# A change to a kernel

A Trainium2 kernel in Tile. Each change is traced through the code before it is run; then its result is given, and at the end why.

## The inputs

From the reference program:

~~~python
D_MODEL = 1024
BATCH = 1
SEQ = 2048
DEPTH = 1
F32 = jnp.float32
HEAD_DIM = 128
GDN_HEADS = 4
GDN_WIDTH = GDN_HEADS * HEAD_DIM
ATTN_Q_HEADS = 4
ATTN_KV_HEADS = 2
ATTN_WIDTH = ATTN_Q_HEADS * HEAD_DIM
ATTN_KV_WIDTH = ATTN_KV_HEADS * HEAD_DIM
MIX_WIDTH = GDN_WIDTH + ATTN_WIDTH
IN_SPLITS = (GDN_WIDTH, GDN_WIDTH, GDN_WIDTH, GDN_WIDTH, 4 * GDN_HEADS, ATTN_WIDTH, ATTN_KV_WIDTH, ATTN_KV_WIDTH)
IN_COLS = sum(IN_SPLITS)
CONV_K = 5
CHUNK = 64
Q_BLOCK = 128
GRID_W = 64
ROPE_THETA = 10000.0
N_GROUPS = 4
EXPERTS_PER_GROUP = 8
N_EXPERTS = N_GROUPS * EXPERTS_PER_GROUP
TOP_K_IN_GROUP = 2
D_EXPERT = 256
MOE_BLOCK = 128
ALPHA = (2.0 * DEPTH) ** 0.25
BETA = (8.0 * DEPTH) ** -0.25
LN_EPS = 1e-5
RMS_EPS = 1e-6
kernel_name = 'hybrid_gdn_axialgqa_hmoe_block'
_drawn_inputs = setup_inputs
def setup_inputs(seed: int = 0) -> dict:
    key = jax.random.key(seed)
    ks = jax.random.split(key, 24)
    L = DEPTH
    nrm = lambda k, shape, scale: jax.random.normal(k, shape, F32) * scale
    gain = lambda k, shape: 1.0 + 0.02 * jax.random.normal(k, shape, F32)
    dt = jnp.exp(jax.random.uniform(ks[6], (L, 2, GDN_HEADS), F32, math.log(1e-3), math.log(1e-1)))
    return {
        'x': nrm(ks[0], (BATCH, SEQ, D_MODEL), 1.0),
        'c': nrm(ks[1], (BATCH, D_MODEL), 1.0),
        'w_ada': nrm(ks[2], (L, D_MODEL, 6 * D_MODEL), 0.5 * D_MODEL ** -0.5),
        'b_ada': nrm(ks[3], (L, 6 * D_MODEL), 0.02),
        'w_in': nrm(ks[4], (L, D_MODEL, IN_COLS), D_MODEL ** -0.5),
        'conv_w': nrm(ks[5], (L, CONV_K, 3 * GDN_WIDTH), CONV_K ** -0.5),
        'a_log': jnp.log(jax.random.uniform(ks[7], (L, 2, GDN_HEADS), F32, 1.0, 16.0)),
        'dt_bias': dt + jnp.log(-jnp.expm1(-dt)),
        'gdn_norm_g': gain(ks[8], (L, HEAD_DIM)),
        'q_norm_g': gain(ks[9], (L, HEAD_DIM)),
        'k_norm_g': gain(ks[10], (L, HEAD_DIM)),
        'attn_norm_g': gain(ks[11], (L, ATTN_WIDTH)),
        'w_out': nrm(ks[12], (L, MIX_WIDTH, D_MODEL), BETA * MIX_WIDTH ** -0.5),
        'ln1_g': gain(ks[13], (L, D_MODEL)),
        'ln1_b': nrm(ks[14], (L, D_MODEL), 0.02),
        'w_group': nrm(ks[15], (L, D_MODEL, N_GROUPS), D_MODEL ** -0.5),
        'b_group': nrm(ks[16], (L, N_GROUPS), 0.01),
        'w_router': nrm(ks[17], (L, D_MODEL, N_EXPERTS), D_MODEL ** -0.5),
        'b_router': nrm(ks[18], (L, N_EXPERTS), 0.01),
        'w1': nrm(ks[19], (L, N_EXPERTS, D_MODEL, D_EXPERT), D_MODEL ** -0.5),
        'w3': nrm(ks[20], (L, N_EXPERTS, D_MODEL, D_EXPERT), D_MODEL ** -0.5),
        'w2': nrm(ks[21], (L, N_EXPERTS, D_EXPERT, D_MODEL), BETA * D_EXPERT ** -0.5),
        'ln2_g': gain(ks[22], (L, D_MODEL)),
        'ln2_b': nrm(ks[23], (L, D_MODEL), 0.02),
    }
def setup_inputs(seed=0):
    import zlib
    import numpy as np
    out = dict(_drawn_inputs(seed))
    spreads = {}
    factors = {'b_ada': 4.116,
     'a_log': 3.795,
     'gdn_norm_g': 200.0,
     'q_norm_g': 8.0,
     'k_norm_g': 8.0,
     'attn_norm_g': 131.4,
     'ln1_b': 7.681,
     'b_group': 200.0,
     'b_router': 200.0,
     'ln2_g': 22.048,
     'ln2_b': 22.997,
     'ln1_g': 7.616,
     'w_group': 3.601,
     'w_router': 3.422,
     'w1': 3.207,
     'w3': 2.997,
     'w2': 2.998}
    for name, (base, spread) in spreads.items():
        noise = np.random.default_rng([zlib.crc32(name.encode()), seed]).standard_normal(out[name].shape)
        drawn = base * np.exp(spread * noise) if base else spread * noise
        out[name] = jnp.asarray(drawn.astype(out[name].dtype))
    for name, factor in factors.items():
        out[name] = (out[name] * factor).astype(out[name].dtype)
    return out
~~~

## The kernel

This version passes the check below. Parts that the changes do not touch are left out, as marked.

~~~python
from contextlib import ExitStack
import numpy as np
import concourse.bacc as bacc
import concourse.bass as bass
import concourse.tile as tile
from concourse import mybir
from concourse.bass_utils import run_bass_kernel_spmd
F32 = mybir.dt.float32
F32R = mybir.dt.float32r
I32 = mybir.dt.int32
AF = mybir.ActivationFunctionType
OP = mybir.AluOpType
AX = mybir.AxisListType
PSUM = bass.MemoryType.PSUM
DRAM = bass.MemoryType.DRAM
D = 1024
S = 2048
NT = S // 128
# ... lines 19 to 45 left out
class Layer:
# ... lines 47 to 50 left out
    def split(self, hi, lo, src, engine=None, copy=None):
        (copy or self.nc.scalar.copy)(hi, src)
        (engine or self.nc.vector).tensor_tensor(lo, src, hi, op=OP.subtract)
    def mm3(self, out, a, b, start, stop):
        mm = self.nc.tensor.matmul
        mm(out, a[0], b[0], start=start, stop=False)
        mm(out, a[0], b[1], start=False, stop=False)
        mm(out, a[1], b[0], start=False, stop=stop)
    def mm3s(self, out, pairs, start, stop):
        mm, n = self.nc.tensor.matmul, len(pairs)
        for k, (a, b) in enumerate(pairs):
            mm(out, a[0], b[0], start=start and k == 0, stop=False)
            mm(out, a[1], b[0], start=False, stop=False)
        for k, (a, b) in enumerate(pairs):
            mm(out, a[0], b[1], start=False, stop=stop and k == n - 1)
# ... lines 66 to 70 left out
    def setup(self, ctx):
# ... lines 72 to 109 left out
        self.d_ao = [dt(f"d_ao{t}", [128, 512]) for t in range(NT)]
# ... lines 111 to 118 left out
        self.d_dir = [dt(f"d_dir{d}", [NT, 128, 2, 4, 128]) for d in range(2)]
        self.d_tt = [dt(f"d_tt{d}", [NT, 128, 4, 128]) for d in range(2)]
        self.d_tz = [dt(f"d_tz{d}", [NT, 128, 4, 32]) for d in range(2)]
    def ada(self, wp):
# ... lines 123 to 125 left out
        cr = wp.tile([8, 128], F32, name="cr", bufs=1)
        nc.sync.dma_start(cr, A["c"].rearrange("o (k p) -> (o k) p", p=128))
        br = wp.tile([48, 128], F32, name="br", bufs=1)
        nc.sync.dma_start(br, A["b_ada"].rearrange("o (k p) -> (o k) p", p=128))
        W = []
        for j in range(0, 16, 2):
            w = wp.tile([128, KT, 256], F32, name="wada")
            nc.sync.dma_start(w, A["w_ada"][0, :, j * 128:(j + 2) * 128].rearrange("(k p) n -> p k n", p=128))
            W.append(w)
# ... lines 135 to 143 left out
        yield
        split = 5
        for j, w in enumerate(W):
            t = wp.tile([128, 256], F32, name="adat", bufs=2)
# ... lines 148 to 203 left out
    def build_block(self, b, kp, done=None):
# ... lines 205 to 208 left out
        ps = done[kp] if done else self.block_transpose(b, kp, self.tp.tile([128, 2, 2, 128], F32, name="tr"))
# ... lines 210 to 214 left out
        sl = slice(2 * kp, 2 * kp + 2)
# ... lines 216 to 228 left out
    def load_w(self, c0, n, engine=None):
        nc = self.nc
        out = []
        for k0 in range(0, KT, 2):
            raw = self.wp.tile([128, 2, 264], F32, name="wraw", bufs=3)[:, :, :n]
            src = self.A["w_in"][0, k0 * 128:(k0 + 2) * 128, c0:c0 + n]
            nc.sync.dma_start(raw, src.rearrange("(k p) n -> p k n", p=128))
            hi, lo = (self.wp.tile([128, 2, 264], F32R, name="w" + z, bufs=8)[:, :, :n] for z in "hl")
# ... lines 237 to 265 left out
    def token_major(self, half, h, which, x, i):
# ... lines 267 to 270 left out
        ps = self.tp.tile([128, 4, 128], F32, name="tr")
# ... lines 272 to 278 left out
        if which > 0:
            o = self.gp.tile([128, 4, 128], F32, name="om", bufs=3)
            nc.scalar.copy(o, ps)
            nc.sync.dma_start(self.d_sh[half][n0:n0 + 4, :, which, h, :].rearrange("n p i -> p n i"), o)
    def gram(self, half, h, x, k, which, g):
        nc = self.nc
        ps = self.sp.tile([128, 4, 128], F32, name="g1")
        for j in range(4):
            s = slice((4 * g + j) * 128, (4 * g + j + 1) * 128)
# ... lines 288 to 293 left out
    def gdn_head_proj(self, half, h):
# ... lines 295 to 304 left out
        def use_q(i):
            self.token_major(half, h, 0, q, i)
            if i == 3:
                nc.sync.dma_start(self.d_gqT[half][h], q)
                for w in range(2):
                    c = slice(half * 8, half * 8 + 8)
# ... lines 311 to 359 left out
    def gates(self):
        nc, tc, cp = self.nc, self.tc, self.cp
        sh = [128, 2, 4, NT]
# ... lines 363 to 371 left out
        col = lambda c, d: c[:, d * 4:d * 4 + 4, None].to_broadcast([128, 4, NT])
# ... lines 373 to 411 left out
        def last():
# ... lines 413 to 430 left out
            self.rq2 = cp.tile([128, 4, NT], F32, name="rq2")
            nc.vector.tensor_tensor(self.rq2, rn[:, 0], rn[:, 0], op=OP.mult)
        def rows():
            ps = self.sp.tile([128, 3, 128], F32, name="g1")
            for i, c in enumerate((gc, nb, eg)):
                nc.tensor.transpose(ps[:, i], f(c), self.ident)
            r = self.gp.tile([128, 4, 128], F32, name="om", bufs=3)[:, :3]
            nc.vector.tensor_copy(r, ps)
            nc.sync.dma_start(self.d_rows.rearrange("a r t -> r a t"), r)
        for lag, part in ((6, cumsum), (9, last), (12, rows)):
# ... lines 441 to 444 left out
    def prep_quad(self, h, q, s0):
        nc, gp = self.nc, self.gp
        half, n0 = q // 2, 4 * q
        chunks = slice(n0, n0 + 4)
        here = slice(n0 % 8, n0 % 8 + 4)
        t = lambda name, bufs: gp.tile([128, 4, 128], F32, name=name, bufs=bufs)
        T = {}
        mul = lambda e, x, y: e.tensor_tensor(x, x, y, op=OP.mult)
        def load():
# ... lines 454 to 457 left out
            for d in range(2):
                r = (d * 4 + h) * NT + n0
# ... lines 460 to 482 left out
        for s, f in steps:
            self.slots.setdefault(s0 + s, []).append(f)
    def diag_inverse(self, h, s0):
        nc, gp = self.nc, self.gp
        T = {}
        rows = lambda b: slice(32 * b, 32 * b + 32)
        part = lambda d, b: slice(d * 64 + b * 16, d * 64 + b * 16 + 16)
        def load():
            T["L"] = gp.tile([128, 32, 32], F32, name="invL")
            for d in range(2):
                for b in range(4):
                    nc.sync.dma_start(T["L"][part(d, b)], self.d_tt[d][:, rows(b), h, rows(b)])
# ... lines 495 to 508 left out
        def end():
            ZT = T["L2"]
            nc.gpsimd.tensor_copy(ZT, T["Z"].rearrange("p a b -> p b a"))
            for d in range(2):
                for b in range(4):
                    t, tt = (T["Z"], ZT) if d == 0 else (ZT, T["Z"])
                    nc.sync.dma_start(self.d_tt[d][:, rows(b), h, rows(b)], tt[part(d, b)])
                    nc.sync.dma_start(self.d_tz[d][:, rows(b), h, :], t[part(d, b)])
        steps = [(0, load), (4, begin)] + [(5 + 4 * l // 3, lambda l=l: row(l)) for l in range(31)] + [(47, end)]
        for s, f in steps:
            self.slots.setdefault(s0 + s, []).append(f)
    def rms_rope(self, v, nh, gain, tt, dst):
# ... lines 521 to 529 left out
        rt = self.rope_tile(tt)
# ... lines 531 to 538 left out
    def rope_tile(self, tt):
        rt = self.ap.tile([128, 2, 128], F32, name="rope", bufs=2)
        self.nc.sync.dma_start(rt, self.A["rope"][tt * 128:(tt + 1) * 128])
        return rt
    def use_v(self, tt, ps):
        nc, ap = self.nc, self.ap
        v = ap.tile([128, 256], F32, name="av")
        nc.scalar.copy(v, ps[:, :256])
        nc.scalar.dma_start(self.d_v[tt * 128:(tt + 1) * 128, :], v)
    def to_heads(self, tt, ps, gain, dst):
        nc, ap = self.nc, self.ap
        k = ap.tile([128, 2, 128], F32, name="ak", bufs=5)
        self.rms_rope(ps[:, :256].rearrange("p (h c) -> p h c", c=128), 2, gain, tt, k)
        def end():
# ... lines 553 to 556 left out
            nc.scalar.copy(o, pt)
            nc.sync.dma_start(dst, o)
        return end
    def use_k(self, tt, ps):
        return self.to_heads(tt, ps, self.kg, self.d_kT[:, :, tt * 128:(tt + 1) * 128].rearrange("h p t -> p h t"))
    def use_q(self, i):
        return lambda tt, ps: self.to_heads(
            tt, ps, self.qg, self.d_qT[i][tt // 2][:, :, (tt % 2) * 128:(tt % 2) * 128 + 128])
    def use_z(self, c0, c1, ab):
        def use(tt, ps):
            nc, ap = self.nc, self.ap
            if ab:
                nc.vector.tensor_copy(self.ab[:, tt], ps[:, c1 - c0:c1 - c0 + 16])
# ... lines 570 to 572 left out
            nc.sync.dma_start(self.d_zg[tt * 128:(tt + 1) * 128, c0:c1], z[:, :c1 - c0])
        return use
    def proj(self):
        nc, tc, cp = self.nc, self.tc, self.cp
        self.hT = {}
        self.ab = cp.tile([128, NT, 16], F32, name="ab")
        self.rn = cp.tile([128, 2, 4, NT], F32, name="rn")
        with self.pool("pc", 1) as self.pc:
            self.ssq = self.pc.tile([128, 2, 4, NT], F32, name="ssq")
            with ExitStack() as ctx:
# ... lines 583 to 588 left out
                self.wp = pool("wp", 1)
# ... lines 590 to 593 left out
                with self.pool("adp", 4) as adp:
                    ada = self.ada(adp)
                    next(ada)
# ... lines 597 to 599 left out
                    next(ada, None)
# ... lines 601 to 657 left out
    def attn_s(self, u, t, i):
# ... lines 659 to 662 left out
        sq = slice(t * 128, t * 128 + 128)
# ... lines 664 to 667 left out
        ps = self.ps_s.tile([128, 512], F32, name="s")
# ... lines 669 to 679 left out
        p, sm, ps, mx, scale = self.pending[u, t]
        self.nc.scalar.activation(p[:, i * 512:i * 512 + 512], ps[i], AF.Exp, bias=mx[:, 4:5], scale=scale,
                                  accum_out=sm[:, i:i + 1])
    def attn_t(self, u, g):
# ... lines 684 to 691 left out
        self.W[u, g] = w
    def attn_o(self, u, g):
# ... lines 694 to 697 left out
        w = self.W.pop((u, g))
        f = lambda x: x.rearrange("p t c -> p (t c)")
        for i in range(2):
            n = 2 * g + i
            v = self.KV["v", j, n // 4]
            self.mm3(self.cur_o, (v[0][:, n % 4], v[1][:, n % 4]), (f(w[0][:, i]), f(w[1][:, i])), n == 0, n == NT - 1)
        if g == NT // 2 - 1:
            oT = ap.tile([128, BLK], F32, name="oT", bufs=2)
            nc.scalar.copy(oT, self.cur_o)
# ... lines 707 to 716 left out
        pt = self.ps_t.tile([128, 2, 128], F32, name="pt")
        for t in range(2):
            nc.tensor.transpose(pt[:, t], self.OT[:, t * 128:t * 128 + 128], self.ident)
        for t in range(2):
            if h == 0:
                self.AO[t] = ap.tile([128, 2, 128], F32, name="ao", bufs=8)
            nc.vector.tensor_scalar(self.AO[t][:, h], pt[:, t], self.RS[:, t:t + 1], None, op0=OP.mult)
    def attn_store(self, u):
        j, b, h = u
        for t in range(2):
            if h == 1:
                self.nc.sync.dma_start(self.d_ao[2 * b + t][:, j * 256:j * 256 + 256], self.AO[t])
    def attention_and_prep(self):
        nc, tc = self.nc, self.tc
        self.KV, self.KVR, self.Q, self.QR, self.P, self.W, self.AO = {}, {}, {}, {}, {}, {}, {}
        with ExitStack() as ctx:
            pool = lambda *a, **k: ctx.enter_context(self.pool(*a, **k))
            self.ps_s = pool("ps_s", PS, space=PSUM)
            self.ps_t = pool("ps_t", PT, space=PSUM)
            self.ps_o = pool("ps_o", 1, space=PSUM)
            self.ap = pool("at", 1)
            self.gp = pool("gd", 1)
            ctx.enter_context(tc.manual_schedule(engines={*MAN(), ET.Pool}))
            self.pending = {}
            units = [(j, b, h) for j in range(2) for b in range(NBLK) for h in range(2)]
            self.slots = {}
            for h in range(4):
                for q in range(4):
                    self.prep_quad(h, q, 4 + 50 * h + 12 * q)
                self.diag_inverse(h, 4 + 50 * h + 62)
            G = NT // 2
            total = len(units) * G
            tiles = 2 * len(units)
            per = tiles // 2
            self.attn_q_raw(0, 0)
            for i in range(4):
                self.attn_kv_raw("k", 0, i)
            self.attn_q(0, 0, copy=nc.vector.tensor_copy)
            for i in range(4):
                self.attn_kv("k", 0, i, copy=nc.vector.tensor_copy, engine=nc.gpsimd if i in (1, 3) else None)
            for i in range(4):
                self.attn_kv_raw("v", 0, i)
            def logits(q, i):
                if q < tiles:
                    self.attn_s(units[q // 2], q % 2, i)
                    if q == per - 2:
                        self.attn_kv_raw("k", 1, i)
                    if q == per - 1:
                        self.attn_kv("k", 1, i)
                    if q == 2:
                        self.attn_kv("v", 0, i)
            def exps(q, i):
                if 0 <= q < tiles:
                    self.attn_exp(units[q // 2], q % 2, i)
            def group(n):
                k = n - G - LAG
                if 0 <= k < total:
                    self.attn_t(units[k // G], k % G)
                k -= 2
                if 0 <= k < total:
                    self.attn_o(units[k // G], k % G)
                    if total // 2 - 12 <= k < total // 2 - 8:
                        self.attn_kv_raw("v", 1, k - total // 2 + 12)
                    if total // 2 - G <= k < total // 2 and k % 2:
                        self.attn_kv("v", 1, (k % G) // 2)
                if k >= G:
                    for at, f in ((0, self.attn_rs), (2, self.attn_out), (4, self.attn_store)):
                        if k % G == at and k // G <= len(units):
                            f(units[k // G - 1])
                self.run_slot(n)
            for q in range(tiles + 4):
                if q == tiles + RQ:
                    for n in sorted(self.slots):
                        self.run_slot(n)
                    self.rec_begin()
                if q % 4 == 1 and q // 4 + 1 < tiles // 4:
                    self.attn_q_raw(*units[2 * (q // 4 + 1)][:2])
                if q % 4 == 3 and q // 4 + 1 < tiles // 4:
                    self.attn_q(*units[2 * (q // 4 + 1)][:2])
                for i in range(4):
# ... lines 797 to 806 stand in the diff
        self.T1 = [self.r0.tile([128, 4, 64], F32, name=f"T1{d}") for d in range(2)]
        for x in self.T1:
            self.nc.gpsimd.memset(x, 0.0)
        for h in range(2):
# ... lines 811 to 819 stand in the diff
        return pools[min(step % bufs, 1)].tile([128, *shape], F32, name=f"{name}{d}",
                                               bufs=bufs - 1 if step % bufs else 1)
    def rec_load_t(self, h):
        step, d = h // 2, h % 2
        n = step if d == 0 else NT - 1 - step
        tt, tz = self.rec_tile(h, "tt", 3, 4, 128), self.rec_tile(h, "tz", 2, 4, 32)
        self.nc.sync.dma_start(tt, self.d_tt[d][n])
        self.nc.sync.dma_start(tz, self.d_tz[d][n])
        self.RL[h] = [n, tt, tz]
    def rec_load(self, h):
        n, d = self.RL[h][0], h % 2
        sh, dr = self.rec_tile(h, "sh", 2, 3, 4, 128), self.rec_tile(h, "dr", 2, 2, 4, 128)
# ... lines 832 to 878 stand in the diff
    def rec_scale(self, h):
        nc, d = self.nc, h % 2
        n, sh = self.RL[h][0], self.RL[h][4]
        mul = lambda e, out, x, c: e.tensor_tensor(out, x, c[:, d, :, n:n + 1].to_broadcast([128, 4, 128]), op=OP.mult)
        mul(nc.gpsimd, sh[:, 2], sh[:, 2], self.beta)
        if h < 2 * NT - 2:
            mul(nc.gpsimd, sh[:, 1], sh[:, 1], self.eglg)
            if h >= 2:
                self.ST[h + 2] = self.piece(8 + 2 * d + h // 2 % 2)
                mul(nc.gpsimd, self.ST[h + 2], self.ST[h], self.egl)
    def rec_key(self, h):
        nc, d = self.nc, h % 2
        n, tt, tz, dr, sh = self.RL[h]
        if h < 2:
            self.R[h] = sh[:, 2]
            return
        pk = self.rp.tile([128, 4, 128], F32, name="pk")
        for j in range(4):
            nc.tensor.matmul(pk[:, j], sh[:, 0, j], self.ST[h][:, j], start=True, stop=True)
        self.R[h] = r = self.piece(4 + 2 * d)
        for j in range(4):
            nc.vector.scalar_tensor_tensor(r[:, j], pk[:, j], self.nbeg[:, d, j, n:n + 1], sh[:, 2, j],
                                           op0=OP.mult, op1=OP.add)
    def rec_new(self, h):
        nc = self.nc
        tt, r = self.RL[h][1], self.R.pop(h)
        pv = self.rp.tile([128, 4, 128], F32, name="pk")
        for j in range(4):
            nc.tensor.matmul(pv[:, j], tt[:, j], r[:, j], start=True, stop=True)
        self.VN[h] = self.piece(5 + 2 * (h % 2))
        nc.scalar.copy(self.VN[h], pv)
    def rec_state(self, h):
        nc, d = self.nc, h % 2
        if h >= 2 * NT - 2:
            return
        pu = self.rp.tile([128, 4, 128], F32, name="pk")
        for j in range(4):
            nc.tensor.matmul(pu[:, j], self.RL[h][4][:, 1, j], self.VN[h][:, j], start=True, stop=True)
        if h < 2:
            self.ST[h + 2] = self.piece(8 + 2 * d)
            nc.vector.tensor_copy(self.ST[h + 2], pu)
        else:
            nc.vector.tensor_tensor(self.ST[h + 2], self.ST[h + 2], pu, op=OP.add)
    def rec_out(self, h, js):
        nc = self.nc
        n, dr, vn = self.RL[h][0], self.RL[h][3], self.VN[h]
        if js[0] == 0:
            self.PO[h] = self.op_.tile([128, 4, 128], F32, name="po")
        po = self.PO[h]
        for j in js:
            if h >= 2:
                nc.tensor.matmul(po[:, j], dr[:, 1, j], self.ST[h][:, j], start=True, stop=False)
            nc.tensor.matmul(po[:, j], dr[:, 0, j], vn[:, j], start=h < 2, stop=True)
        if js[-1] == 3:
            ov = self.oacc(n).rearrange("p (h c) -> p h c", c=128)
            if n in self.done:
                nc.vector.tensor_tensor(ov, ov, po, op=OP.add)
            else:
                nc.scalar.copy(ov, po)
            self.done.add(n)
    def recurrence(self):
        nc, tc = self.nc, self.tc
        self.tiles = [NT // 2 - 1 - p // 2 if p % 2 == 0 else NT // 2 + p // 2 for p in range(NT)]
        oacc = [*self.raw[1], self.op.tile([128, 2048], F32, name="oacc")]
        place = [oacc[p // 4][:, p % 4 * 512:p % 4 * 512 + 512] for p in range(NT)]
        self.oacc = lambda n: place[self.tiles.index(n)]
        with ExitStack() as ctx:
            pool = lambda *a, **k: ctx.enter_context(self.pool(*a, **k))
            self.rp = pool("rp", 3, space=PSUM)
            self.op_ = pool("rpo", 2, space=PSUM)
            self.mp = pool("rpm", 3, space=PSUM)
            self.lp = pool("rl", 1)
            ctx.enter_context(tc.manual_schedule(engines={ET.PE}))
            self.done = set()
            turns, go = 2 * NT, self.rec_go
            at = lambda f, h, *a: f(h, *a) if 0 <= h < turns else None
            for f in (self.rec_load_t, self.rec_load):
                for h in (2, 3):
                    f(h)
            for f in (self.rec_key, self.rec_new, self.rec_state):
                for h in range(2):
                    f(h)
            self.rec_out(0, (0, 1, 2, 3))
            for h in (4, 5):
                self.rec_load_t(h)
# ... lines 964 to 986 stand in the diff
                    self.mix_weight(len(self.wo))
                if h == MIX_AT:
                    self.MX = {}
                    self.bcast_row(self.xg[2][:, :512], self.A["attn_norm_g"], 0, 512)
                    self.mix_in(0)
                    self.mix_in(1)
    def mix_gate(self):
        nc = self.nc
        pt = self.mp.tile([48, 128], F32, name="mg")
        nc.tensor.transpose(pt, self.mod, self.ident)
        r = self.xg[0][:48, :128]
        nc.vector.tensor_copy(r, pt)
        nc.sync.dma_start(self.d_mod.rearrange("(a b) -> a b", b=128), r)
        self.gt1 = self.xg[2]
        self.bcast_row(self.gt1, self.d_mod, 2 * D, D)
        self.wo = []
    def mix_weight(self, k):
        nc = self.nc
        raw = self.xg[k % 2]
        nc.sync.dma_start(raw, self.A["w_out"][0, k * 128:(k + 1) * 128, :])
        nc.vector.tensor_tensor(raw, raw, self.gt1, op=OP.mult)
        w = [self.op.tile([128, D], F32R, name=f"wo{z}{k}") for z in "hl"]
        self.split(w[0], w[1], raw)
        self.wo.append(w)
    def mix_setup(self, ec):
        nc, A = self.nc, self.A
        row = lambda name, n=D: ec.tile([128, n], F32, name=name)
        self.sc2, self.sh2 = row("sc2"), row("sh2")
        self.g1, self.b1 = row("g1"), row("b1")
        self.bcast_row(self.g1, A["ln1_g"], 0, D)
        self.bcast_row(self.b1, A["ln1_b"], 0, D)
        self.bcast_row(self.sc2, self.d_mod, 4 * D, D)
        self.bcast_row(self.sh2, self.d_mod, 3 * D, D)
        nc.gpsimd.tensor_scalar(self.g1, self.g1, ALPHA, None, op0=OP.mult)
        nc.gpsimd.tensor_scalar(self.b1, self.b1, ALPHA, None, op0=OP.mult)
        nc.gpsimd.tensor_scalar(self.sc2, self.sc2, 1.0, None, op0=OP.add)
        self.wr = ec.tile([128, KT, 64], F32, name="wr")
        nc.gpsimd.memset(self.wr, 0.0)
        self.halves = ec.tile([128, 36], F32, name="halves")
        nc.vector.tensor_tensor(self.halves, self.ident[:, 0:36], self.ident[:, 64:100], op=OP.add)
        nc.sync.dma_start(self.wr[:, :, 0:4], A["w_group"][0].rearrange("(k p) n -> p k n", p=128))
        nc.sync.dma_start(self.wr[:, :, 4:36], A["w_router"][0].rearrange("(k p) n -> p k n", p=128))
        self.br = ec.tile([128, 36], F32, name="br")
        self.bcast_row(self.br[:, 0:4], A["b_group"], 0, 4)
        self.bcast_row(self.br[:, 4:36], A["b_router"], 0, 32)
    def mix_in(self, p):
        nc, A, wp = self.nc, self.A, self.mw if p > 1 else self.r0
        t = self.tiles[p]
        tok = slice(t * 128, t * 128 + 128)
        zg = self.op.tile([128, 512], F32, name="zg", bufs=2)
        nc.sync.dma_start(zg, self.d_zg[tok])
        ao = wp.tile([128, 512], F32, name="aot", bufs=2) if p > 1 else self.xg[1][:, p * 512:p * 512 + 512]
        nc.sync.dma_start(ao, self.d_ao[t])
        x = self.raw[0][p % 3 // 2][:, p % 3 % 2 * D:p % 3 % 2 * D + D]
        nc.sync.dma_start(x, A["x"][0, tok, :])
        m = wp.tile([128, 512], F32, name="sq", bufs=1) if p > 1 else self.xg[0][:, p * 512:p * 512 + 512]
        ss = wp.tile([128, 5], F32, name="ss", bufs=2)
        o = self.oacc(t)
        for h in range(4):
            nc.scalar.activation(m[:, h * 128:h * 128 + 128], o[:, h * 128:h * 128 + 128], AF.Square,
                                 accum_out=ss[:, h:h + 1])
        nc.scalar.activation(m, ao, AF.Square, accum_out=ss[:, 4:5])
        nc.vector.tensor_tensor(ss[:, 0:4], ss[:, 0:4], self.rq2[:, :, t], op=OP.mult)
        self.rsqrt(ss[:, 0:4], ss[:, 0:4], 1.0 / 128, 1e-6)
        nc.vector.tensor_tensor(ss[:, 0:4], ss[:, 0:4], self.rn[:, 0, :, t], op=OP.mult)
        self.rsqrt(ss[:, 4:5], ss[:, 4:5], 1.0 / 512, 1e-6)
        for h in range(4):
            s = slice(h * 128, h * 128 + 128)
            nc.vector.scalar_tensor_tensor(o[:, s], o[:, s], ss[:, h:h + 1], zg[:, s], op0=OP.mult, op1=OP.mult)
        ang = self.ang if p > 1 else self.xg[2][:, :512]
        nc.vector.scalar_tensor_tensor(ao, ao, ss[:, 4:5], ang, op0=OP.mult, op1=OP.mult)
        self.MX[p] = (o, ao, x)
    def mix_transpose(self, t):
        nc, wp = self.nc, self.mw
        m, x = self.MX[t][:2], self.MX.pop(t)[2]
        mT = []
        for i in range(2):
            pt = self.tp.tile([128, 4, 128], F32, name="tr")
            for j in range(4):
                nc.tensor.transpose(pt[:, j], m[i][:, j * 128:(j + 1) * 128], self.ident)
            w = [wp.tile([128, 4, 128], F32R, name=f"mT{z}", bufs=4) for z in "hl"]
# ... lines 1068 to 1070 left out
    def mix_product(self, t, j):
        nc = self.nc
        mT, x = self.mT[t]
        s = slice(j * 512, j * 512 + 512)
        ps = self.pp.tile([128, 512], F32, name="mx")
# ... lines 1076 to 1078 left out
    def mix_norm(self, y, x, scale, shift, eps):
        nc, wp = self.nc, self.mw
        mv = wp.tile([128, 2], F32, name="lnmv")
        self.ln_moments(wp, x, mv)
        yield
# ... lines 1084 to 1086 left out
        yield
        nc.vector.scalar_tensor_tensor(y, y, mv[:, 1:2], shift, op0=OP.mult, op1=OP.add)
        yield
    def mix_norms(self, t):
        nc = self.nc
        tok = slice(self.tiles[t] * 128, self.tiles[t] * 128 + 128)
        x, h = self.mT.pop(t)[1], self.xg[t % 3]
        yield from self.mix_norm(x, x, self.g1, self.b1, 1e-5)
        nc.sync.dma_start(self.d_x1[tok], x)
        yield from self.mix_norm(h, x, self.sc2, self.sh2, 1e-5 * ALPHA * ALPHA)
        nc.sync.dma_start(self.d_h[tok], h)
        self.H2[t] = h
    def turns(self, *gens):
        gens = list(gens)
        while gens:
            gens = [g for g in gens if next(g, self) is not self]
    def mix_router_in(self, t):
        nc, wp, h = self.nc, self.mw, self.H2.pop(t)
        self.HT[t] = []
        for i in range(2):
# ... lines 1107 to 1110 left out
            nc.scalar.copy(hT, pt)
            self.HT[t].append(hT)
    def mix_router(self, t):
        nc, hT = self.nc, self.HT.pop(t)
        pl = self.qp.tile([128, 128], F32, name="sm")
        for k in range(KT):
            c = slice(64 * (k % 2), 64 * (k % 2) + 64)
            nc.tensor.matmul(pl[c], self.wr[:, k], hT[k // 4][:, k % 4], start=k < 2, stop=k >= KT - 2)
        lT = self.rtp.tile([128, 128], F32, name="lT", bufs=2)
        nc.scalar.copy(lT, pl)
        def end():
            pl = self.qp.tile([128, 36], F32, name="sm")
            nc.tensor.matmul(pl, lT, self.halves, start=True, stop=True)
            nc.vector.tensor_tensor(self.lg[:, t], pl, self.br, op=OP.add)
        return end
    def route_setup(self, rp):
        nc = self.nc
        t = lambda name, shape, dt=F32: rp.tile(shape, dt, name=name)
        def row(name, n, base, step, cm=0, parts=128):
            i = t(name + "i", [parts, n], I32)
            nc.gpsimd.iota(i, pattern=[[step, n]], base=base, channel_multiplier=cm)
# ... lines 1132 to 1136 left out
        self.ent = t("ent", [128, NT, 2, 2])
        i = t("enti", [128, NT // 2, 2], I32)
        for o, (step, base) in enumerate(((-128, S // 2 - 128), (128, S // 2))):
            nc.gpsimd.iota(i[:, :, o], pattern=[[step, NT // 2]], base=base, channel_multiplier=1)
# ... lines 1141 to 1165 left out
        self.lg = t("lg", [128, NT, 36])
# ... lines 1167 to 1179 left out
        nc, rp, V, P = self.nc, self.rtp, self.nc.vector, self.nc.gpsimd
# ... lines 1181 to 1184 left out
        V.tensor_reduce(gm, gl, axis=AX.X, op=OP.max)
# ... lines 1186 to 1189 left out
        V.tensor_reduce(gp, ex, axis=AX.X, op=OP.add)
# ... lines 1191 to 1208 left out
        V.scalar_tensor_tensor(den, e2, 1.0, gp, op0=OP.add, op1=OP.mult)
# ... lines 1210 to 1215 left out
    def route_one(self, t):
        nc, rp, V = self.nc, self.rtp, self.nc.vector
        T = lambda name, n: rp.tile([128, n], F32, name=name + "_1", bufs=3)
        gl, el = self.lg[:, t, 0:4], self.lg[:, t, 4:36]
        gm, b = T("gm", 1), T("b", 4)
        V.tensor_reduce(gm, gl, axis=AX.X, op=OP.max)
        yield
        g = T("g", 4)
        V.scalar_tensor_tensor(g, gl, gm, self.rev4, op0=OP.is_equal, op1=OP.mult)
        yield
        V.tensor_reduce(b[:, 0:1], g, axis=AX.X, op=OP.max)
        yield
        V.tensor_scalar(g, g, b[:, 0:1], NEG, op0=OP.not_equal, op1=OP.mult)
        yield
# ... lines 1230 to 1232 left out
        yield
        V.max(v, em)
        yield
        o = [T(f"o{c}", 32) for c in range(2)]
        V.scalar_tensor_tensor(o[0], em, v[:, 0:1], self.rev32, op0=OP.is_equal, op1=OP.mult)
        yield
        V.tensor_reduce(b[:, 1:2], o[0], axis=AX.X, op=OP.max)
        yield
        V.tensor_scalar(o[0], o[0], b[:, 1:2], None, op0=OP.is_equal)
        yield
        V.scalar_tensor_tensor(o[1], o[0], -64.0, self.rev32, op0=OP.mult, op1=OP.add)
        yield
        V.scalar_tensor_tensor(o[1], em, v[:, 1:2], o[1], op0=OP.is_equal, op1=OP.mult)
        yield
        V.tensor_reduce(b[:, 2:3], o[1], axis=AX.X, op=OP.max)
        yield
        V.tensor_scalar(o[1], o[1], b[:, 2:3], None, op0=OP.is_equal)
        yield
        oh = T("oh", 32)
        V.tensor_tensor(oh, o[0], o[1], op=OP.add)
        ex = T("ex", 4)
        V.tensor_scalar(ex, gl, gm, None, op0=OP.subtract)
        self.RO[t] = o, oh, ex, v
    def weigh_one(self, t):
        nc, V = self.nc, self.nc.vector
# ... lines 1258 to 1264 left out
    def place_one(self, t):
        nc, rp, V = self.nc, self.rtp, self.nc.vector
        o, oh = self.RO[t][:2]
        ps = self.qp.tile([128, 32], F32, name="sm")
        nc.tensor.matmul(ps, self.onesm[0:1, :], self.ecap[0:1, :], start=True, stop=False)
        nc.tensor.matmul(ps, self.onesm, self.seen, start=False, stop=False)
        nc.tensor.matmul(ps, self.strict, oh, start=False, stop=True)
        seen = rp.tile([128, 32], F32, name="seen", bufs=2)
        V.tensor_tensor(seen, self.seen, oh, op=OP.add)
        self.seen = seen
        yield
# ... lines 1276 to 1278 left out
        yield
        self.SI[t] = rp.tile([128, 2, 1], I32, name="si_1", bufs=4)
        V.tensor_copy(self.SI[t], sl)
    def route_place(self):
        nc, rp, V, P = self.nc, self.rtp, self.nc.vector, self.nc.gpsimd
        t0, T, o, oh = self.RT
        t = lambda name, *s, dt=F32: rp.tile([128, T, *s], dt, name=name)
        before = t("before", 32)
# ... lines 1287 to 1292 left out
        ps = self.qp.tile([128, T, 32], F32, name="sm")
        f = lambda x: x.rearrange("p t e -> p (t e)")
        nc.tensor.matmul(f(ps), self.strict, f(oh), start=True, stop=False)
        nc.tensor.matmul(f(ps), self.onesm, f(before), start=False, stop=True)
        yield
        pos = t("pos", 32)
        V.tensor_tensor(pos, ps, self.ecap[:, None].to_broadcast([128, T, 32]), op=OP.add)
        yield
# ... lines 1301 to 1303 left out
        yield
# ... lines 1305 to 1320 left out
    def route_end(self, rp):
        nc, V, wp = self.nc, self.nc.vector, self.rtp
        t = lambda name, shape, dt=F32: wp.tile(shape, dt, name=name)
        ps = self.qp.tile([128, 64], F32, name="sm")
        nc.tensor.matmul(ps[:32, 0:1], self.seen, self.ones[1.0], start=True, stop=True)
        cnt, few, c = t("cnt", [32, 1]), t("few", [32, 3]), t("blocks", [32, 1])
# ... lines 1327 to 1336 left out
        V.scalar_tensor_tensor(key, c, 32.0, self.first, op0=OP.mult, op1=OP.add)
# ... lines 1338 to 1354 left out
        V.tensor_tensor(j, j, end, op=OP.add)
        at, le, es = t("at", [64, 32]), t("le", [64, 2, 32]), t("es", [64, 2])
# ... lines 1357 to 1364 left out
        self.nb = rp.tile([1, 1], F32, name="blocks")
        V.tensor_copy(self.nb, n[0:1])
        rows = t("blk", [64, 128, 2])
        nc.gpsimd.indirect_dma_start(out=rows.rearrange("b c o -> b (c o)"), out_offset=None,
                                     in_=self.d_tab.rearrange("(b c) o -> b (c o)", c=128),
                                     in_offset=bass.IndirectOffsetOnAxis(ap=ri, axis=0))
        ps = self.qp.tile([128, 64], F32, name="sm")
# ... lines 1372 to 1383 left out
        ps = self.qp.tile([128, 2, 64], F32, name="sm")
        for c in range(2):
            nc.tensor.transpose(ps[:, c], rows[:, :, c], self.ident[:64, :64])
# ... lines 1387 to 1391 left out
    def quads_rows(self, rp, seat):
        nc, V, n = self.nc, self.nc.vector, 4 * QS
        t = lambda name, shape, dt=F32: self.rtp.tile(shape, dt, name=name)
        ps = self.qp.tile([128, 64], F32, name="sm")
# ... lines 1396 to 1399 left out
        V.tensor_scalar(ri, e, 16.0, None, op0=OP.mult)
        self.qrows = rows = t("qblk", [n, 128, 2])
        nc.gpsimd.indirect_dma_start(out=rows.rearrange("b c o -> b (c o)"), out_offset=None,
                                     in_=self.d_tab.rearrange("(b c) o -> b (c o)", c=128),
                                     in_offset=bass.IndirectOffsetOnAxis(ap=ri, axis=0))
        ps = self.qp.tile([128, 64], F32, name="sm")
# ... lines 1406 to 1409 left out
    def quads_end(self, rp):
        nc, V, rows = self.nc, self.nc.vector, self.qrows
        t = lambda name, shape, dt=F32: self.rtp.tile(shape, dt, name=name)
        ps = self.qp.tile([128, 2, QS], F32, name="sm")
        for o in range(2):
            for c in range(4):
                nc.tensor.matmul(ps[32 * c:32 * c + 32, o], rows[:, 0:32, o], self.pick[:, c], start=True, stop=True)
# ... lines 1417 to 1420 left out
        tok, two = t("qtok", [128, QS]), t("qtwo", [128, QS])
# ... lines 1422 to 1427 left out
    def mix(self, ctx0):
        nc, tc = self.nc, self.tc
        with ExitStack() as ctx:
# ... lines 1431 to 1445 left out
            last = NT - 1
            for t in range(last):
# ... lines 1448 to 1453 left out
                self.turns(self.mix_norms(t))
                if t in (8, 12):
                    self.turns(self.route_place())
# ... lines 1457 to 1460 left out
                if t + 2 < NT:
                    self.mix_in(t + 2)
                if t in (4, 8, 12):
                    self.load_expert(self.raw[1][t // 4 - 1], slice(SECOND, SECOND + 1), t // 4 - 1)
# ... lines 1465 to 1473 left out
            next(place)
            lg.append(self.mix_router(last - 2))
            next(norms)
            next(norms)
            self.mix_router_in(last - 1)
            lg.pop(0)()
            self.turns(norms, self.route_one(last - 3), place)
# ... lines 1481 to 1484 left out
            self.turns(self.route_one(last - 2), self.route_one(last - 1))
# ... lines 1486 to 1488 left out
            def rest():
                for t in (3, 2, 1):
                    yield from self.place_one(last - t)
                    self.scatter(last - t)
            def end():
                add()
                yield from self.route_one(last)
            self.turns(rest(), end())
            self.turns(self.place_one(last))
            self.weigh_one(last)
            self.scatter(last)
            for u in range(3):
                self.load_expert(self.raw[0][u], slice(0, 1), u)
# ... lines 1502 to 1527 left out
    def split_unit(self, i, u):
# ... lines 1529 to 1532 left out
        nc.scalar.copy(w[0], raw)
# ... lines 1534 to 1552 left out
        nc, ps = self.nc, self.HID.pop(i)
# ... lines 1554 to 1565 left out
    def block_y(self, i):
# ... lines 1567 to 1569 left out
        for c in range(2):
            s = slice(c * 512, c * 512 + 512)
# ... lines 1572 to 1597 left out
    def quad_xt(self, q):
        nc = self.nc
        self.xqT = xqT = self.mw.tile([128, KT, 128], F32, name="xqT")
        for a in range(2):
# ... lines 1602 to 1604 left out
            (nc.scalar.copy if a else nc.vector.tensor_copy)(xqT[:, 4 * a:4 * a + 4], pt)
    def quad_hid(self, q, u):
        if u == 0:
            self.qh = self.qpp.tile([128, 512], F32, name="qh")
        for j in range(4):
            for c in range(4):
                p = slice(32 * c, 32 * c + 32)
# ... lines 1612 to 1615 left out
        nc, ps = self.nc, self.qh
# ... lines 1617 to 1619 left out
    def quad_gt(self, q):
# ... lines 1621 to 1625 left out
        nc.scalar.copy(self.qgT, pt)
    def quad_y(self, q):
        nc = self.nc
        y = self.yq = self.mw.tile([128, D], F32, name="ye", bufs=2)
        for h in range(2):
            s = slice(h * 512, h * 512 + 512)
            po = self.op2.tile([128, 512], F32, name="yo")
            for k in range(2):
                for c in range(4):
                    p = slice(32 * c, 32 * c + 32)
# ... lines 1636 to 1642 left out
    def quads(self):
        at = {}
        def put(n, f, *a):
            at.setdefault(n, []).append(lambda: f(*a))
# ... lines 1647 to 1666 left out
    def blocks(self, seq, extra):
        self.XG, self.WU, self.XT, self.HID, self.GA, self.GT, self.EX, self.YE = ({} for _ in range(8))
        self.seq = seq
        at = lambda f, n, *a: f(seq[n], *a) if 0 <= n < len(seq) else None
# ... lines 1671 to 1706 left out
    def experts(self):
        nc, tc, A = self.nc, self.tc, self.A
        with ExitStack() as ctx:
# ... lines 1710 to 1718 left out
            self.blocks(list(range(SB)), self.quads())
# ... lines 1720 to 1725 left out
            with tc.If(n > SB):
                for g0 in range(SB, 64, 6):
                    with tc.If(n > g0):
                        self.blocks(list(range(g0, g0 + 6)), {})
    def tail(self):
        nc, tc, A = self.nc, self.tc, self.A
        with self.pool("tail", 1) as wp:
            row = lambda t: slice(t * 128, t * 128 + 128)
            Y = [wp.tile([128, D], F32, name=f"y{t}") for t in range(NT)]
            g2, b2 = self.g2, self.b2
            for t in range(NT):
                nc.sync.dma_start(Y[t], self.d_x1[row(t)])
            mv = [wp.tile([128, 3], F32, name=f"mv{t}") for t in range(NT)]
            sq = wp.tile([128, D], F32, name="sq")
            def stats(t):
# ... lines 1741 to 1748 left out
                self.ln_moments(wp, y, m)
                act(m[:, 1:2], m[:, 1:2], AF.Sqrt, bias=self.eps[1e-5])
            def scale(t):
                y, m = Y[t], mv[t]
                nc.vector.reciprocal(m[:, 1:2], m[:, 1:2])
                if t >= NT - TP:
# ... lines 1755 to 1761 left out
            def shift(t):
                if t < NT - TP:
                    nc.vector.tensor_tensor(Y[t], Y[t], b2, op=OP.add)
                    nc.scalar.dma_start(A["out"][0, row(t), :], Y[t])
            with tc.manual_schedule(engines={ET.DVE, ET.Activation, ET.Pool}):
                nc.scalar.activation(mv[0][:, 2:3], self.eps[1e-5], AF.Sqrt)
                for t in range(NT + TL):
                    for f, lag in ((stats, 0), (scale, SL), (shift, TL)):
                        if 0 <= t - lag < NT:
# ... lines 1771 to 1798 left out
def kernel(**inputs):
# ... lines 1800 to 1802 left out
    A = {}
    for n, a in arrays.items():
        A[n] = nc.dram_tensor(f"in_{n}_dram", a.shape, mybir.dt.from_np(a.dtype), kind="ExternalInput").ap()
    A["out"] = nc.dram_tensor("out_0_dram", (1, S, D), F32, kind="ExternalOutput").ap()
# ... lines 1807 to 1811 left out
~~~

## The check

Each version is built for the chip and then run in the instruction-level simulator with its race detector on. The run must end, and the outputs must be finite and agree with the reference within bounds. A version can fail by a data race, a semaphore race, a deadlock, NaN or inf, wrong values, a read of memory that it has not written, or a refusal by the build. The simulator fills memory that was never written with NaN and refuses most reads of bytes that still belong to an earlier tile. Tile gives a tile its slot at its first write; tiles of one tag take their slots in the order in which the code first writes them, while other ready work may be reordered; a deadlock over slots is found when the kernel is built.

## Change 1, to the kernel above

~~~diff
--- before.py
+++ after.py
@@ -797,10 +797,10 @@
                     logits(q, i)
                     exps(q - 1, i)
                     group(4 * q + i)
-                    if q >= tiles and i % 2:
-                        self.rec_go(i // 2)
-                        if q == tiles + 3:
-                            self.rec_scale(i // 2)
+                    if q >= tiles and i == 1:
+                        self.rec_go(0)
+                    if q == tiles + 3 and i % 2:
+                        self.rec_scale(i // 2)
             self.mg = lambda w: self.mp.tile([128, 4, w], F32, name="mg")
     def rec_begin(self):
         self.RL, self.R, self.ST, self.VN, self.PO, self.prep = {}, {}, {}, {}, {}, {}
@@ -811,9 +811,9 @@
             self.rec_load_t(h)
             self.rec_load(h)
         self.mg = lambda w: self.ps_s.tile([128, 512], F32, name="s")[:, :4 * w].rearrange("p (h c) -> p h c", h=4)
-    def rec_go(self, h):
-        if h < 2 * NT:
-            next(self.prep.setdefault(h, self.rec_prep(h)))
+    def rec_go(self, step):
+        if step < NT:
+            next(self.prep.setdefault(step, self.rec_prep(step)))
     def rec_tile(self, h, name, bufs, *shape):
         step, d = h // 2, h % 2
         pools = (self.r0, self.lp if step else None)
@@ -832,47 +832,47 @@
         self.nc.sync.dma_start(sh, self.d_sh[n // 8][n % 8])
         self.nc.sync.dma_start(dr, self.d_dir[d][n])
         self.RL[h] += [dr, sh]
-    def rec_prep(self, h):
+    def rec_prep(self, step):
         nc, wp = self.nc, self.r0
-        step, d = h // 2, h % 2
-        n, tt, tz = self.RL[h][:3]
+        tt, tz = ([self.RL[2 * step + d][i] for d in range(2)] for i in (1, 2))
         rows = lambda b: slice(32 * b, 32 * b + 32)
         mm = lambda *a: nc.tensor.matmul(*a, start=True, stop=True)
-        ps, T1 = self.mg, self.T1[d]
-        W = wp.tile([128, 4, 32], F32, name=f"W{d}")
-        W2 = wp.tile([128, 4, 64], F32, name=f"V{d}")
-        blocks = [(2 * p, 2 * p + 1) if d == 0 else (2 * p + 1, 2 * p) for p in range(2)]
-        for b in (2 * d, 2 * d + 1):
-            nc.scalar.copy(T1[rows(b), :, rows(b % 2)], tz[rows(b)])
+        ps, T1 = self.mg, self.T1
+        W = wp.tile([128, 4, 32], F32, name="W")
+        W2 = wp.tile([128, 4, 64], F32, name="V")
+        blocks = [(d, i, i + 1 - 2 * (i % 2)) for i in range(4) for d in (i % 2,)]
+        for b in range(4):
+            nc.scalar.copy(T1[b // 2][rows(b), :, rows(b % 2)], tz[b // 2][rows(b)])
         w = ps(32)
-        for i, t in blocks:
-            for j in range(4):
-                mm(w[rows(t), j], tt[rows(i), j, rows(t)], tz[rows(i), j])
-        for i, t in blocks:
-            nc.scalar.copy(W[rows(t)], w[rows(t)])
-        yield
-        x = ps(32)
-        i, t = map(rows, blocks[d])
         for j in range(4):
-            mm(x[t, j], tt[t, j, t], W[t, j])
-        for i, t in blocks:
-            for j in range(4):
-                mm(x[rows(i), j], W[rows(t), j], tt[rows(t), j, rows(t)])
-        i, t = blocks[d]
-        nc.scalar.copy(T1[rows(t), :, rows(i % 2)], x[rows(t)])
-        for i, t in blocks:
-            nc.vector.tensor_copy(tt[rows(i), :, rows(t)], x[rows(i)])
-        yield
-        i, t = (slice(0, 64), slice(64, 128)) if d == 0 else (slice(64, 128), slice(0, 64))
+            for d, i, t in blocks:
+                mm(w[rows(t), j], tt[d][rows(i), j, rows(t)], tz[d][rows(i), j])
+        nc.scalar.copy(W, w)
+        yield
+        x = ps(64).rearrange("p h (d c) -> p d h c", d=2)
+        for j in range(4):
+            for d, i, t in (blocks[0], blocks[3]):
+                mm(x[rows(t), d, j], tt[d][rows(t), j, rows(t)], W[rows(t), j])
+            for d, i, t in blocks:
+                mm(x[rows(i), d, j], W[rows(t), j], tt[d][rows(t), j, rows(t)])
+        for d, i, t in (blocks[0], blocks[3]):
+            nc.scalar.copy(T1[d][rows(t), :, rows(i % 2)], x[rows(t), d])
+        for d, i, t in blocks:
+            nc.vector.tensor_copy(tt[d][rows(i), :, rows(t)], x[rows(i), d])
+        yield
+        halves = [(0, slice(0, 64), slice(64, 128)), (1, slice(64, 128), slice(0, 64))]
         w = ps(64)
         for j in range(4):
-            mm(w[t, j], tt[i, j, t], T1[i, j])
-        nc.scalar.copy(W2[t], w[t])
+            for d, i, t in halves:
+                mm(w[t, j], tt[d][i, j, t], T1[d][i, j])
+        nc.scalar.copy(W2, w)
         yield
         x = ps(64)
         for j in range(4):
-            mm(x[i, j], W2[t, j], tt[t, j, t])
-        nc.vector.tensor_copy(tt[i, :, t], x[i])
+            for d, i, t in halves:
+                mm(x[i, j], W2[t, j], tt[d][t, j, t])
+        for d, i, t in halves:
+            nc.vector.tensor_copy(tt[d][i, :, t], x[i])
         yield
     def piece(self, i):
         return self.raw[0][i // 4][:, i % 4 * 512:i % 4 * 512 + 512].rearrange("p (h c) -> p h c", c=128)
@@ -964,23 +964,20 @@
                 self.rec_load(h)
             self.mix_gate()
             for i in range(4):
-                go(2)
-                go(3)
-            go(4)
-            go(4)
+                go(1)
+            for h in (6, 7):
+                self.rec_load_t(h)
             for h in range(2, turns + 1):
                 at(self.rec_scale, h)
                 at(self.rec_key, h)
-                go(h + 2)
+                go(h // 2 + 1)
                 at(self.rec_out, h - 1, (0, 1))
                 at(self.rec_new, h)
-                go(h + 2)
-                go(h + 3)
+                go(h // 2 + 1)
                 at(self.rec_out, h - 1, (2, 3))
                 at(self.rec_state, h)
-                go(h + 3)
-                if h + 4 < turns:
-                    self.rec_load_t(h + 4)
+                if h + 6 < turns:
+                    self.rec_load_t(h + 6)
                 if h + 4 < turns:
                     self.rec_load(h + 4)
                 if h % W_OUT[0] == 1 and h >= W_OUT[1] and len(self.wo) < KT:
~~~

### Trace

1. The hunks in order.
- Hunk 1: `rec_go(0)` once per `q` from `tiles` to `tiles + 3`, at `i == 1`; `rec_scale(0)`, `rec_scale(1)` stay at `q == tiles + 3`. Touches PSUM tag `s` through `self.mg`.
- Hunk 2: `rec_go` counts steps (0 to 15) instead of turns.
- Hunk 3: `rec_prep(step)` handles both directions. Tags `W`, `V` replace `W{d}`, `V{d}`; `blocks` becomes triples; stage-two `x` becomes `ps(64)` viewed `[128, d, h, 32]`; `W` and `W2` are copied whole; matmuls are reordered with `j` outermost.
- Hunk 4: `go(1)` four times; `rec_load_t` for 6, 7 up front and `h + 6` in the loop; `go(h // 2 + 1)` twice a turn. Touches tags `tt{d}` (3 slots), `tz{d}` (2 slots), PSUM tag `mg`.

2. Generator count. `rec_prep` has four `yield`s. Step 0 gets four calls (four values of `q`), step 1 four. In the loop, h=2 and 3 give `go(2)` four times; h=28, 29 give `go(15)` four times; h=30 to 32 give step 16 or more, stopped by `step < NT`. No generator is exhausted. Step s+1 completes during turns 2s and 2s+1, ahead of `rec_new(2s + 2)`.

3. Are the `RL` entries present? `rec_prep(2)` first runs at h=2 and reads `RL[4]`, `RL[5]`, set by `for h in (4, 5): self.rec_load_t(h)`. Step 3 at h=4 needs 6, 7, the new up-front loads. Step 4 at h=6 needs 8, 9, loaded at h=2, 3. Step 15 at h=28 needs 30, 31, loaded at h=24, 25; `h + 6 < turns` ends the loads at 31. `rec_load(h + 4)` finds `RL[h + 4]` two turns old.

4. Slots for the earlier loads. `rec_tile` puts steps 0, 3, 6 of `tt` in the single `r0` slot and steps 1, 2, 4, 5 in two `lp` slots. The load for step 3 (h=6) waits for readers of step 0's `tt`: prep 0 and `rec_new(0)`, both issued above it. At the end of h=2 the load for step 4, d=0, takes step 1's slot, last read by `rec_new(2)` in that same turn; h=3 mirrors this for d=1. For `tz`, step 3 reuses step 1's slot, freed by the four `go(1)` placed before the loads; step 4's `tz0` reuses step 2's, read only in stage one of prep 2, issued by the first `go(2)` at h=2. Each slot is released by work already issued, so no cycle forms.

5. Index values. `blocks` = (0,0,1), (1,1,0), (0,2,3), (1,3,2). The old d=0 pairs were (0,1), (2,3); d=1 pairs (1,0), (3,2). These agree. `T1[b // 2]` takes b=0,1 for d=0 and b=2,3 for d=1, as `(2 * d, 2 * d + 1)` did. `(blocks[0], blocks[3])` is the old `blocks[d]` for each direction.

6. Whole-tile copies. In stage one the t values 1, 0, 3, 2 cover all four quadrants of `w`, so `nc.scalar.copy(W, w)` reads only written PSUM. In stage three `halves` writes `w[64:128]` and `w[0:64]`, covering `W2`. For stage-two `x`: d=0 gets rows(1), rows(0), rows(2); d=1 gets rows(2), rows(1), rows(3). The copies read `x[rows(1), 0]`, `x[rows(2), 1]` and `x[rows(i), d]`, all among those. Per `j`, d=0 uses columns j·64 to j·64+31 and d=1 the next 32, so no output overlaps. 256 fp32 is 1 KiB, inside one bank. Every matmul is `start=True, stop=True`, so cleared written-bits leave data alone and nothing accumulates. SBUF use in `r0` shrinks.

7. Do neighbouring matmuls from different row tiles write one bank × quadrant? The Trainium skill, TensorE: Matmul & The Clock Gate, states that the row tile follows the operands' start partition, the column tile the output's, and that matmuls in distinct row groups run concurrently. The Trainium skill, PSUM — Partial Sum Buffer, states that two TensorE writes from different row tiles of one tiling mode into one bank × quadrant collide, and that software must synchronise them. Tile gives two TensorE instructions queue order only.

8. Stage one, as (row tile → output quadrant): 0→1, 1→0, 2→3, 3→2. Each quadrant is fed by a single row tile for every `j`. Stage three: rows 0–63 → partitions 64–127 and the reverse; stage four likewise, one row tile per half. These three stages are free of the collision.

9. Stage two. Every operand starts at `rows(t)`. For one `j`, in order:
- `blocks[0]`, t=1: row 1 → quadrant 1.
- `blocks[3]`, t=2: row 2 → quadrant 2.
- (0,0,1): row 1 → quadrant 0.
- (1,1,0): row 0 → quadrant 1.
- (0,2,3): row 3 → quadrant 2.
- (1,3,2): row 2 → quadrant 3.
Quadrant 1 of the single `x` bank is written by row tiles 1 and 0; quadrant 2 by row tiles 2 and 3. All are 32×32 tiles with 32 output columns. The columns differ by `d`, but the same page says a different address in one bank × quadrant still collides.

10. Did the old code avoid this? For d=0 it wrote row 1→1, row 1→0, row 3→2; for d=1 row 2→2, row 0→1, row 2→3, each direction in its own PSUM tile. One row tile per quadrant held there. The merge into one `ps(64)` tile removes that separation.

11. Is anything between the conflicting pair? The first and fourth matmul of j=0 write disjoint columns and share no data dependency; all six need only `W` from one copy and `tt`, so they issue back to back with no semaphore wait. Program-order start and end does not prevent overlap, since tiles in different row groups start nanoseconds apart. The conflict is reached at the second `rec_go(0)`, `q == tiles + 1`, and again in every step.

12. Remaining places. ScalarE and VectorE both read `x` quadrants 1 and 2; Tile serialises two engines on one bank within a tensor. The vector writes into `tt[d]` follow the matmul reads by tracked dependency. `T1[d]` for the next step is rewritten after stage three's reads, also tracked. Every prep stage is written after the loads it needs (steps 3 and 4), and Tile tracks its reads of them.

13. Weighing. Counts, indices, slots and coverage all close. One fault remains: unordered TensorE writes from different row tiles into bank × quadrant 1 and 2 of the stage-two `x`, present in the instruction stream on every schedule and met before any output is formed. The arithmetic matches the old code, so wrong values would only follow from the collision. The forecast is a PSUM bank conflict, reported as a data race.

Verdict before the run: it fails with a data race (chance of passing: 14 in 100).

### Result

The version failed with a data race.

~~~text
PsumBankConflict: PSUM bank conflict (core 0): PE WRITE(s_17381) and the earlier PE WRITE(s_17381) both use PSUM bank 3, partitions 32-63, and nothing orders them: the earlier instruction is PE instruction #8591 and engine PE is only synchronized with PE instructions through #8572. PSUM collision: two Tensor Engine matmuls from different row tiles (stationary operands at SBUF partitions 32 and 0, tiling mode 32x32) write the same PSUM bank quadrant (partitions 32-63 and 32-63) without ordering. The PE array runs different row tiles of one tiling mode concurrently; on trn2 this is NRT error 1004 (PSUM_COLLISION) at 4 or more fp32 columns per matmul and silently wrong sums at 1-2 columns.
Prior Instruction I-17382 :  PE Matmult out=[dt.float32@s_17381_set+16384:[[512, 32], [1, 32]]] in=[dt.float32@W_17281_set+4096:[[128, 32], [1, 32]], dt.float32@tt0_17041_set+16416:[[512, 32], [1, 32]]] start_tensor_calc=True stop_tensor_calc=True tile_size=(32, 32) tile_position=(32, 32) 
Current Instruction I-17385 :  PE Matmult out=[dt.float32@s_17381_set+16416:[[512, 32], [1, 32]]] in=[dt.float32@tt1_17049_set:[[512, 32], [1, 32]], dt.float32@W_17281_set:[[128, 32], [1, 32]]] start_tensor_calc=True stop_tensor_calc=True tile_size=(32, 32) tile_position=(0, 32) 
~~~

## Trying a fix

Step 9 found it: the stage-two `x` of `rec_prep` takes row tile 1 (I-17382, `W` at partition 32) and row tile 0 (I-17385, `tt1`) into partitions 32-63 of bank 3. A repair needs one PSUM tile per direction; stages one, three and four are clean.

~~~diff
--- before.py
+++ after.py
@@ -850,14 +850,14 @@
         nc.scalar.copy(W, w)
         yield
-        x = ps(64).rearrange("p h (d c) -> p d h c", d=2)
+        x = [ps(32) for d in range(2)]
         for j in range(4):
             for d, i, t in (blocks[0], blocks[3]):
-                mm(x[rows(t), d, j], tt[d][rows(t), j, rows(t)], W[rows(t), j])
+                mm(x[d][rows(t), j], tt[d][rows(t), j, rows(t)], W[rows(t), j])
             for d, i, t in blocks:
-                mm(x[rows(i), d, j], W[rows(t), j], tt[d][rows(t), j, rows(t)])
+                mm(x[d][rows(i), j], W[rows(t), j], tt[d][rows(t), j, rows(t)])
         for d, i, t in (blocks[0], blocks[3]):
-            nc.scalar.copy(T1[d][rows(t), :, rows(i % 2)], x[rows(t), d])
+            nc.scalar.copy(T1[d][rows(t), :, rows(i % 2)], x[d][rows(t)])
         for d, i, t in blocks:
-            nc.vector.tensor_copy(tt[d][rows(i), :, rows(t)], x[rows(i), d])
+            nc.vector.tensor_copy(tt[d][rows(i), :, rows(t)], x[d][rows(i)])
         yield
         halves = [(0, slice(0, 64), slice(64, 128)), (1, slice(64, 128), slice(0, 64))]
~~~

In `x[0]` quadrants 0 and 1 come from row tile 1 and quadrant 2 from row tile 3; in `x[1]` quadrants 2 and 3 come from row tile 2 and quadrant 1 from row tile 0. No quadrant has two row tiles. Two slots are now live together: `mg` has three, and `s` likely has at least four, since four logits tiles are pending. The remaining risk is a fault in the earlier loads that the collision hid; a pass is likely. Chance of passing: 88 in 100.

The patched version passed the check.

The patched version passed, so the collision is gone in the simulator and nothing behind it fails there; it was not run on a chip. Each direction has its own PSUM tile, and no quadrant of either has two row tiles, so the patch cures the fault. It gives up the shared stage-two tile: two slots are live together. The try's "A repair needs one PSUM tile per direction" is too strong: a wait between the two directions' matmuls would also order them. The slot count of `s` stands in left-out lines and was assumed, with "likely"; the pass bears out only that it suffices.

## Why change 1 failed

The rule is in the message and in the Trainium skill, PSUM — Partial Sum Buffer, which agree: TensorE writes from different row tiles of one tiling mode may not reach one bank × quadrant unsynchronised, whatever the columns. Before the change each direction wrote its own `ps(32)` tile, and two live tiles take separate banks. A chip would be harmed: at 32 fp32 columns that page gives error 1004.

The trace in hindsight. Step 9 decided it, and step 10 named the lost separation.

Step 11 is false in "need only `W` from one copy and `tt`": they also need the slot of the PSUM tile `x`. A wait for that slot stands before the first of the six, not between the conflicting pair, so the step's conclusion holds. Step 3's "two turns old" is false for h = 2 and 3: `RL[6]` and `RL[7]` are set just before the loop, which is still early enough.

Step 11's `q == tiles + 1` fits the tag `s` in the message. Steps 3 and 4 rest on `recurrence`, `rec_begin` and `rec_tile`, which the listing and the diff together print in full; the patched version keeps those loads and slot counts, and its pass settles them for the build and simulator. The quadrant-2 pair, which the message does not report, is absent from the patched version.

To carry over. When matmuls whose operands span fewer than 128 partitions are moved from separate PSUM tiles into one tile, list each one's operand start partition against its output quadrant. Two row tiles of one tiling mode that reach one bank × quadrant without a wait can collide even in disjoint columns.
